# A change to a kernel

A Trainium2 kernel in raw Bass. Each change is traced through the code before it is run; then its result is given, and at the end why.

## The inputs

From the reference program:

~~~python
D_MODEL = 1024
BATCH = 1
SEQ = 256
DEPTH = 2
DEC_BATCH = 8
DEC_SEQ = 4
PAST_LEN = 2048
PAGE_SIZE = 128
RET_HEADS = 8
RET_DK = 64
RET_DV = 128
GLA_HEADS = 4
GLA_DK = 128
GLA_DV = 256
GLA_GATE_RANK = 16
GLA_GATE_NORM = 16.0
RWKV_HEADS = 16
RWKV_HD = 64
RWKV_W = RWKV_HEADS * RWKV_HD
RWKV_DECAY_RANK = 64
RWKV_A_RANK = 64
RWKV_GATE_RANK = 128
RWKV_GN_EPS = 64e-5
D_FF = 2816
N_EXPERTS = 8
TOP_K = 2
N_BRANCH = 3
CHUNK = 64
ROPE_BASE = 10000.0
EPS = 1e-6
RET_PROJ = 2 * RET_HEADS * RET_DK + 2 * RET_HEADS * RET_DV
GLA_PROJ = 2 * GLA_HEADS * GLA_DK + 2 * GLA_HEADS * GLA_DV + GLA_GATE_RANK
RWKV_PROJ = 3 * RWKV_W + RWKV_DECAY_RANK + RWKV_A_RANK + RWKV_GATE_RANK
MERGE_COLS = N_BRANCH * D_MODEL
IN_COLS = RET_PROJ + GLA_PROJ + RWKV_PROJ + MERGE_COLS
kernel_name = 'hybrid_retention_rwkv7_gla_decoder_step'
~~~

The reference program's inputs, by name, type and shape:

~~~text
x_prompt: float32 [1, 256, 1024]
x_sample: float32 [8, 4, 1024]
state_ret: float32 [2, 8, 8, 64, 128]
state_gla: float32 [2, 8, 4, 128, 256]
state_rwkv: float32 [2, 8, 16, 64, 64]
state_shift: float32 [2, 8, 3328]
norm_mix: float32 [2, 1024]
norm_ffn: float32 [2, 1024]
w_in: float32 [2, 1024, 12560]
gla_gk_up: float32 [2, 16, 512]
gla_gk_bias: float32 [2, 512]
gla_norm_w: float32 [2, 256]
rwkv_mu: float32 [2, 3328]
rwkv_w0: float32 [2, 1024]
rwkv_w_up: float32 [2, 64, 1024]
rwkv_a0: float32 [2, 1024]
rwkv_a_up: float32 [2, 64, 1024]
rwkv_g_up: float32 [2, 128, 1024]
rwkv_kk_scale: float32 [2, 1024]
rwkv_ka: float32 [2, 1024]
rwkv_rk: float32 [2, 16, 64]
rwkv_ln_w: float32 [2, 1024]
rwkv_ln_b: float32 [2, 1024]
w_branch: float32 [2, 3, 1024, 1024]
w_out: float32 [2, 1024, 1024]
ffn_w1: float32 [1, 1024, 2816]
ffn_w3: float32 [1, 1024, 2816]
ffn_w2: float32 [1, 2816, 1024]
moe_router: float32 [1, 1024, 8]
moe_w1: float32 [1, 8, 1024, 2816]
moe_w3: float32 [1, 8, 1024, 2816]
moe_w2: float32 [1, 8, 2816, 1024]
norm_final: float32 [1024]
~~~

## The kernel

This version passes the check below. Parts that the changes do not touch are left out, as marked.

~~~python
from contextlib import ExitStack, contextmanager
import numpy as np
import concourse.bass as bass
from concourse import mybir
F32 = mybir.dt.float32
U32 = mybir.dt.uint32
U8 = mybir.dt.uint8
ALU = mybir.AluOpType
ACT = mybir.ActivationFunctionType
D = 1024
DEPTH = 2
NP = 256
NB, NT = 8, 4
NS = NB * NT
T = NP + NS
TILE = 128
PAST = 2048
KT = D // 128
# ... lines 19 to 26 left out
NE = 8
CAP = 88
FIXED = NE - 1
# ... lines 30 to 130 left out
class Signals:
    def __init__(self, nc, phase):
        self.nc, self.phase, self.sems = nc, phase, {}
    def __call__(self, name):
        if name not in self.sems:
            self.sems[name] = self.nc.alloc_semaphore(name=f"{self.phase}_{name}")
# ... lines 137 to 140 left out
        sig = Signals(nc, name)
        with nc.Block() as block:
            yield block, sig
def rep(ap, axis, n):
    shape = list(ap.shape)
    return ap.unsqueeze(axis).to_broadcast(shape[:axis] + [n] + shape[axis:])
def wide(ap, n):
    return ap.to_broadcast(list(ap.shape[:-1]) + [n])
def build(nc, xT_in, w_mix, w_lora, w_rank, w_gkup, vec_in, vecf_in, router_in, w_ff, s_ret, s_gla, s_rw,
# ... lines 150 to 152 left out
    xT = sb("xT", [128, KT, T])
# ... lines 154 to 169 left out
    psum = nc.alloc_psum_tensor("psum", [128, 8 * 512], F32)
    bank = [psum[:, 512 * i:512 * i + 512] for i in range(8)]
    def cst(name):
        o, n = TABLE_AT[name]
        return table[:, o:o + n]
    ident, ones, headones, eye64 = cst("ident"), cst("ones"), cst("headones"), cst("eye64")
# ... lines 176 to 191 left out
    def grant(eng, *sems, by=1):
        for sem in sems:
            eng.sem_inc(sem, by)
# ... lines 195 to 249 left out
        before = STREAM[p - 1][1] if p else 0
# ... lines 251 to 299 left out
    def retention(nc, block, sig, layer, projected):
# ... lines 301 to 335 left out
        def _(pe):
            pe.wait_ge(projected("bank_free"), 3 * RING)
            with pe.Fori(0, PAIRS) as i:
# ... lines 339 to 356 left out
                nc.tensor.transpose(B[4][0:NS, 256:384], kr[:, SAMPLE], ident).then_inc(sig("kT"), 1)
# ... lines 358 to 453 left out
        def _(dve):
            grant(dve, sig("y"))
            with dve.Fori(0, PAIRS) as i:
# ... lines 457 to 460 left out
                nc.vector.tensor_tensor(c2[:, 1, :], B[1][:, 0:T], cst("ksin"), ALU.mult).then_inc(sig("cs"), 1)
# ... lines 462 to 480 left out
                nc.vector.tensor_tensor(kseq[0:NS], rep(ktokS[0:NS].rearrange("p h d -> p (h d)"), 1, NB),
                                        wide(cst("inseq")[0:NS].unsqueeze(2), 128), ALU.mult).then_inc(sig("kseq"), 1)
# ... lines 483 to 499 left out
    def gated_linear(nc, block, sig, layer, retained):
# ... lines 501 to 557 left out
        def _(pe):
# ... lines 559 to 577 left out
            def square_sum(i):
                pe.wait_ge(sig("o"), 2 * i + 2)
                pe.wait_ge(sig("stS"), NB * i + NB)
                for h in range(2):
                    last = mm(B[2][:, 0:T], ones, osq[:, h, :], start=(h == 0), stop=(h == 1))
                last.then_inc(sig("ss"), 1)
            def values_to_tokens(i):
                if i:
                    pe.wait_ge(sig("ln"), i)
                for t in range(2):
                    for h in range(2):
                        transpose(B[2][:, 256 * t + 128 * h:][:, 0:128], v(i, h)[:, 128 * t:128 * t + 128], ident)
                for h in range(2):
                    for r in range(4):
                        last = mm(B[3][NS * r:NS * r + NS, 128 * h:128 * h + 128], v(i, h)[:, SAMPLE], ident,
                                  start=True, stop=True)
                last.then_inc(sig("vT"), 1)
            def keys_to_tokens(i):
                pe.wait_ge(sig("kend"), i + 1)
                for t in range(3):
                    last = transpose(B[4][:, 128 * t:128 * t + 128], kend[:, 128 * t:128 * t + 128], ident)
# ... lines 599 to 604 left out
            def output(i, h):
# ... lines 606 to 612 left out
                mm(ob[:, SAMPLE], vtokS[0:NS, f], attS[0:NS, :], start=True, stop=False)
# ... lines 614 to 620 left out
            def sample_states(i):
                pe.wait_ge(sig("kseq"), i + 1)
                pe.wait_ge(sig("fin"), i + 1)
                for n in range(2):
                    for r in range(4):
                        rows = slice(NS * r, NS * r + NS)
# ... lines 627 to 630 left out
            for i in range(GLA_H):
                for L in range(NL):
                    scores(i, L)
                    rw(4)
                    if L == 1 and i:
                        square_sum(i - 1)
# ... lines 637 to 648 left out
            square_sum(GLA_H - 1)
        @block.scalar
        def _(act):
# ... lines 652 to 692 left out
            grant(act, sig("row"), by=2)
# ... lines 694 to 721 left out
        def _(dve):
# ... lines 723 to 738 left out
            def scale_keys(i):
# ... lines 740 to 743 left out
                tt(copies(kend[:, NP:]), rep(k(i)[:, SAMPLE], 1, 4), rep(fend[:, SAMPLE], 1, 4),
# ... lines 745 to 751 left out
            def take(i, L):
# ... lines 753 to 755 left out
                if L == 0:
# ... lines 757 to 760 left out
                    tt(attS[0:NS], ps[0:NS, 256:288], ident[0:NS, 0:NS], ALU.mult)
                    tt(att, both, rep(ident, 1, 2), ALU.mult).then_inc(sig("att"), 1)
                else:
                    dve.wait_ge(sig("att"), NL * i + L)
                    mask = level_mask(LEVELS[L - 1])
                    if LEVELS[L - 1] <= 2:
                        pred(attS[0:NS], mask[0:NS, 0:NS], ps[0:NS, 256:288])
                    pred(att, rep(mask, 1, 2), both).then_inc(sig("att"), 1)
# ... lines 769 to 775 left out
            def sequence_keys(i):
                dve.wait_ge(sig("ktok"), i + 1)
                tt(kseq, rep(ktokS, 1, 2), wide(cst("inseq4").unsqueeze(2), 128), ALU.mult).then_inc(sig("kseq"), 1)
# ... lines 779 to 801 left out
            grant(dve, sig("mixed"), sig("step"), by=2)
# ... lines 803 to 836 left out
    def rwkv(nc, block, sig, layer):
# ... lines 838 to 863 left out
        P1, P2, W, XX, P3, E = bank[0:6]
        LORA_W, LORA_A, LORA_G = P1, P2, P3
        SIDE_BANK = bank[6], bank[7]
# ... lines 867 to 870 left out
        TILES = (0, 0), (1, 1), (0, 1), (1, 0)
        nlev = len(LEVELS64) - 1
        keep64 = cst("keep64")
# ... lines 874 to 914 left out
        def _(pe):
# ... lines 916 to 940 left out
            def scores(i):
# ... lines 942 to 947 left out
                for n, src in enumerate((bt, kt)):
                    for cp in range(2):
                        for h, r in TILES:
# ... lines 951 to 954 left out
            def scores_rest(i):
# ... lines 956 to 960 left out
                for cp in range(2):
                    for h, r in TILES:
# ... lines 963 to 965 left out
                for h, g in TILES:
                    mm(half(BY_HEAD2[h], g)[:, 2 * CH:2 * CH + GT], half(at_rt, h)[:, 0, window(g)],
                       half(bt, h)[:, group(g)], start=True, stop=True)
                for h, g in TILES:
                    mm(half(BY_HEAD2[h], g)[:, 3 * CH:3 * CH + 2 * GT].rearrange("p (m s) -> p m s", m=2),
                       half(bt, h)[:, window(g)], half(at_rt, h)[:, :, group(g)], start=True, stop=True)
                for h, g in TILES:
                    mm(half(BY_HEAD2[h], g)[:, 3 * CH + 2 * GT:3 * CH + 3 * GT], half(kt, h)[:, window(g)],
                       half(at_rt, h)[:, 0, group(g)], start=True, stop=True)
                for h, g in TILES:
                    last = mm(half(BY_HEAD2[h], g)[:, 3 * CH + 3 * GT:4 * CH], half(kt, h)[:, window(g, NS)],
                              half(at_rt, h)[:, 1, group(g)], start=True, stop=True)
                last.then_inc(sig("X_init_ps"), 1)
            def to_tokens(out, name, *sources):
                for n, src in enumerate(sources):
                    last = nc.tensor.transpose(out[:, 128 * n:128 * n + 128], src, ident)
# ... lines 982 to 1025 left out
            def right_side(i):
# ... lines 1027 to 1041 left out
                for b in range(NB // 2):
                    for h, g in TILES:
# ... lines 1044 to 1046 left out
            def key_value(i):
# ... lines 1048 to 1051 left out
                for cp in range(2):
                    for r, h in TILES:
# ... lines 1054 to 1066 left out
            def carry(i):
# ... lines 1068 to 1073 left out
                for cp in range(2):
                    for r, h in TILES:
# ... lines 1076 to 1078 left out
            def output_early(i):
                for cp in range(2):
                    for r, h in TILES:
                        mm(unit(half(OUT[r], h), 2 * cp + r), half(vtok, r)[:, 2 * cp + h], half(PkPr, r)[:, 2 * cp + h, 1],
                           start=(cp == 0), stop=False)
                for cp in range(2):
                    for r, h in TILES:
# ... lines 1086 to 1088 left out
                for g, h in TILES:
# ... lines 1090 to 1095 left out
            def sample_state(i):
                pe.wait_ge(sig("Q"), i + 1)
                pe.wait_ge(sig("seq"), i + 1)
                for b in range(NB // 2):
                    for g, h in TILES:
# ... lines 1101 to 1184 left out
        def _(act):
            cp = ACT.Copy
            def ac(out, in_, func, **kw):
                return nc.scalar.activation(out, in_, func, **kw)
# ... lines 1189 to 1197 left out
            def gates(i):
# ... lines 1199 to 1204 left out
                nc.scalar.preload_act_table_set("natural_log_exp_and_others")
# ... lines 1206 to 1284 left out
        def _(dve):
            tt, stt, ts = nc.vector.tensor_tensor, nc.vector.scalar_tensor_tensor, nc.vector.tensor_scalar
            pred, copy = nc.vector.copy_predicated, nc.vector.tensor_copy
            def then(ins, name, n):
                ins.then_inc(sig(name), 1)
                dve.wait_ge(sig(name), n)
# ... lines 1291 to 1326 left out
            def to_chunk_end(i):
                dve.wait_ge(sig("eend"), i + 1)
                for n, (src, dst) in enumerate(((bt, bh), (kt, kh))):
                    tt(chunks(dst), chunks(src), wide(eend[:, 0:4].unsqueeze(2), CH), ALU.mult)
                    last = tt(bk[:, :, NS * n:NS * n + GT].rearrange("p g (b t) -> p g b t", t=NT),
# ... lines 1332 to 1334 left out
            def decayed_states(i):
# ... lines 1336 to 1341 left out
                tt(dgm, rep(eye64, 1, 3), wide(edec[i % 2][:, 1:4].unsqueeze(2), CH), ALU.mult).then_inc(sig("dgm"), 1)
# ... lines 1343 to 1347 left out
            def clear_inverse(i):
                copy(X, rep(eye64, 1, 6))
                copy(XT, rep(eye64, 1, 6)).then_inc(sig("eye"), 1)
            def start_inverse(i):
                dve.wait_ge(sig("X_init_ps"), i + 1)
                dve.wait_ge(sig("eye"), i + 1)
                pred(by_head(X), rep(first_mask, 2, 2), SCORES2[:, :, 0:3 * CH].rearrange("p h (c s) -> p c h s", c=3))
                copy(AT[:, 4:6, 0:GT], SCORES2[:, :, 3 * CH:3 * CH + GT]).then_inc(sig("X"), 1)
                pred(Po, rep(sample_mask[3], 1, 2), SCORES2[:, :, 3 * CH + GT:3 * CH + 2 * GT]).then_inc(sig("Po"), 1)
                pred(XT[:, 4:6, 0:GT], rep(sample_mask[0], 1, 2), SCORES2[:, :, 3 * CH:3 * CH + GT])
                pred(Pk[:, :, 0:GT], rep(sample_mask[2], 1, 2), SCORES2[:, :, 3 * CH + 2 * GT:3 * CH + 3 * GT])
                dve.wait_ge(sig("Po"), i + 1)
                pred(Po, rep(sample_mask[4], 1, 2), SCORES2[:, :, 3 * CH + 3 * GT:4 * CH]).then_inc(sig("Ps"), 1)
                dve.wait_ge(sig("AT"), i + 1)
                pred(by_head(XT[:, 0:4]), rep(rep(mask64(1), 1, 2), 1, 2), score_units(0, 0)).then_inc(sig("XT"), 1)
            def mask_scores(i):
                tt(by_head(bPb[:, :, 1]), score_units(0, 1), rep(rep(cst("causal64"), 1, 2), 1, 2), ALU.mult)
                tt(PkPr.rearrange("p (c h) m s -> p c h (m s)", h=2),
                   SCORES[:, :, 2 * 128:4 * 128].rearrange("p h (c x) -> p c h x", c=2),
                   rep(rep(cst("strict_causal64"), 1, 2), 1, 2), ALU.mult).then_inc(sig("Pk"), 1)
            def level(i, n):
                dve.wait_ge(sig("X_ps"), i * nlev + n + 1)
                if n == 0:
                    pred(XT[:, 4:6, 0:GT], rep(sample_mask[1], 1, 2), u(W[:, 6 * CH:8 * CH], 2)[:, :, 0:GT])
                if n < nlev - 1:
                    pred(X[:, 0:4], rep(mask64(LEVELS64[n + 1], True), 1, 4), u(XX[:, 0:NP], 4))
                pred(XT[:, 0:4], rep(mask64(LEVELS64[n + 1]), 1, 4), u(XX[:, NP:2 * NP], 4)).then_inc(sig("X"), 1)
            def sequence_keys(i):
                dve.wait_ge(sig("ktok"), i + 1)
                tt(bkseq.rearrange("p b h s -> p b (h s)"), rep(ktok[:, 4:6].rearrange("p h s -> p (h s)"), 1, NB // 2),
                   wide(cst("ingroup").unsqueeze(2), 2 * CH), ALU.mult).then_inc(sig("seq"), 1)
# ... lines 1379 to 1431 left out
            copy(Po, rep(eye64[:, GT:2 * GT], 1, 2)).then_inc(sig("padded"), 1)
            dve.wait_ge(sig("padded"), 1)
            then(copy(Pk[:, :, NS:NS + GT], rep(eye64[:, 0:GT], 1, 2)), "padded", 2)
# ... lines 1435 to 1490 left out
    def mix_out(nc, block, sig, layer, delta):
# ... lines 1492 to 1495 left out
        SUM, OUT, DOWN, LG = bank[7], bank[4:7], bank[4:6], bank[0]
# ... lines 1497 to 1515 left out
        def _(pe):
            def logits(k):
# ... lines 1518 to 1520 left out
                last = nc.tensor.matmul(LG[0:NE, 0:T], router[:, k, :], xT[:, k, :], start=(k == 0), stop=(k == KT - 1))
                if k == KT - 1:
                    last.then_inc(sig("logits"), 1)
            for n in range(2 * RING):
# ... lines 1525 to 1529 left out
                for k in range(KT):
                    if n == 1:
                        pe.wait_ge(delta("y"), k + 1)
                    mm = nc.tensor.matmul(bank[n % 4][:, 0:T], ring[:, n % RING, k, :], x[k], start=(k == 0),
# ... lines 1534 to 1548 left out
            nc.tensor.matmul(SUM[:, 0:T], ones, sqacc, start=True, stop=False)
            if not dense:
                logits(5)
            pe.wait_ge(sig("square"), KT)
            nc.tensor.matmul(SUM[:, 0:T], ones, sq[:, 1, :], start=False, stop=True).then_inc(sig("sum"), 1)
# ... lines 1554 to 1556 left out
            if dense:
                for n in range(UP_SLABS):
# ... lines 1559 to 1562 left out
                    for k in range(KT):
                        if n == 0:
                            pe.wait_ge(sig("normed"), k + 1)
                        mm = nc.tensor.matmul(bank[n % 4][:, 0:T], ring[:, n % RING, k, :], hT[:, k, :],
                                              start=(k == 0), stop=(k == KT - 1))
                    mm.then_inc(slab_done, 1)
                for m in range(KT):
                    if m >= 2:
                        pe.wait_ge(sig("mixed"), KT + m - 1)
                    for c in range(3):
# ... lines 1573 to 1576 left out
                        slab_products(pe, j % RING, DOWN[m % 2][:, 0:T], hid, n=6 if c == 2 else KT, k0=KT * c, last=FT)
        @block.scalar
        def _(act):
            ac = nc.scalar.activation
            def square(n):
                act.wait_ge(sig("mixed"), n + 1)
                if n % KT >= 2:
                    act.wait_ge(sig("summed"), n - 1 - n // KT)
                ac(sq[:, n % 2, :], xT[:, n % KT, :], ACT.Square).then_inc(sig("square"), 1)
            for m in range(KT):
# ... lines 1587 to 1589 left out
                ac(gate[:, m % 2, :], bank[2 * m % 4][:, 0:T], ACT.Sigmoid).then_inc(sig("gate"), 1)
            nc.scalar.preload_act_table_set("natural_log_exp_and_others")
            for k in range(KT):
                square(k)
            act.wait_ge(sig("sum"), 1)
            ac(lnv, SUM[:, 0:T], ACT.Ln, scale=1.0 / D, bias=eps).then_inc(sig("lnv"), 1)
            act.wait_ge(sig("lnv"), 1)
            ac(rs, lnv, ACT.Exp, scale=-0.5).then_inc(sig("rs"), 1)
            if dense:
                for f in range(FT):
# ... lines 1600 to 1602 left out
                    ac(act1[:, f % 2, :], bank[2 * f % 4][:, 0:T], ACT.Silu).then_inc(sig("silu"), 1)
                for k in range(KT):
                    square(KT + k)
        @block.vector
        def _(dve):
            tt, stt = nc.vector.tensor_tensor, nc.vector.scalar_tensor_tensor
            def add_slab(n, src):
                tt(xT[:, n % KT, :], xT[:, n % KT, :], src, ALU.add).then_inc(sig("mixed"), 1)
            def add_square(n):
                dve.wait_ge(sig("square"), n + 1)
# ... lines 1613 to 1617 left out
            if not dense:
                tt(router[:, :, :], router[:, :, :], wide(vec[:, V_FFN:V_FFN + KT].unsqueeze(2), NE),
                   ALU.mult).then_inc(sig("router"), 1)
            for m in range(KT):
# ... lines 1622 to 1624 left out
                tt(part[:, m % 2, :], bank[n % 4][:, 0:T], gate[:, m % 2, :], ALU.mult).then_inc(sig("part"), 1)
# ... lines 1626 to 1632 left out
            if dense:
                dve.wait_ge(sig("rs"), 1)
                for k in range(KT):
                    stt(out=hT[:, k, :], in0=xT[:, k, :], scalar=vec[:, V_FFN + k:V_FFN + k + 1], in1=rs, op0=ALU.mult,
                        op1=ALU.mult).then_inc(sig("normed"), 1)
                for f in range(FT):
# ... lines 1639 to 1641 left out
                    tt(hid[:, f, :], bank[n % 4][:, 0:T], act1[:, f % 2, :], ALU.mult).then_inc(sig("product"), 1)
                for m in range(KT):
                    dve.wait_ge(slab_done, FF0 + UP_SLABS + 3 * m + 3)
                    add_slab(KT + m, DOWN[m % 2][:, 0:T])
# ... lines 1646 to 1648 left out
        return rs
    def experts(nc, block, sig, layer, merge, rs):
        w = Work()
        w.at = 8 * T
        htok, htok2 = w(2, D), w(2, 128)
# ... lines 1654 to 1660 stand in the diff
        before, ctlf = w(MAXP, NE), w(MAXP + 1)
        pick = w(2, 3, CAP)
        gather, gated = w(3, CAP), w(3, CAP)
        scatter = w(T)
        hg, hid = w(KT, CAP), w(FT, CAP)
        act1, oT, otok = w(2, CAP), w(2, CAP), w(2, 128)
        lnv = w(T)
        sq = hid.rearrange("p f c -> p (f c)")[:, 0:4 * T].rearrange("p (n t) -> p n t", n=4)
        down_ring = proj[:, :, :].rearrange("p n t -> p (n t)")[:, 0:6 * D].rearrange("p (s k n) -> p s k n", s=6, k=KT)
# ... lines 1670 to 1676 stand in the diff
        def passes(eng):
            eng.wait_ge(sig("ctl"), 1)
            return eng.value_load(ctl[0:1, MAXP:MAXP + 1], min_val=1, max_val=MAXP)
        def count(p, per, k):
            i, done = p
            return i * per + (done * per + k)
# ... lines 1683 to 1685 left out
        def _(sp):
            def freed_up(p, n):
                if n >= RING:
                    return count(p, FF_SLABS, FF0 + n - RING + 1)
                return count(p, FF_SLABS, FF0 - FF_SLABS + max(range(n, UP_SLABS, RING)) + 1)
            def load_up(p, e, n):
                load_ff_slab(sp, e, n, n % RING, freed_up(p, n))
            def load_down(p, e, d):
                if d >= DRING:
                    sp.wait_ge(slab_done, count(p, FF_SLABS, FF0 + UP_SLABS + d - DRING + 1))
                else:
                    sp.wait_ge(slab_done, count(p, FF_SLABS, FF0 - DRING + d + 1))
# ... lines 1698 to 1710 left out
            with sp.Fori(0, rest) as i:
                e = sp.value_load(ctl[0:1, bass.ds(i, 1)], min_val=0, max_val=NE)
                following = sp.value_load(ctl[0:1, bass.ds(i + 1, 1)], min_val=0, max_val=NE)
# ... lines 1714 to 1734 left out
        def _(pe):
            mm = nc.tensor.matmul
            def logits_to_tokens():
                pe.wait_ge(sig("lgn"), 1)
                for i in range(2):
                    nc.tensor.transpose(LT[:, NE * i:NE * i + NE], lgn[0:NE, 128 * i:128 * i + 128], ident[0:NE, 0:NE])
                for r in range(4):
                    mm(LT[NS * r:NS * r + NS, 2 * NE:3 * NE], lgn[0:NE, SAMPLE], ident[0:NE, 0:NE], start=True, stop=True)
                for i in range(2):
                    mm(LT[:, NE * (3 + i):NE * (4 + i)], rs[0:1, 128 * i:128 * i + 128], ones[0:1, 0:NE], start=True,
                       stop=True)
                for r in range(4):
                    last = mm(LT[NS * r:NS * r + NS, 5 * NE:6 * NE], rs[0:1, SAMPLE], ones[0:1, 0:NE], start=True,
                              stop=True)
                last.then_inc(sig("lt"), 1)
            def tokens(i):
                for k in range(KT):
                    last = nc.tensor.transpose(bank[2 + 2 * i + k // 4][:, 128 * (k % 4):128 * (k % 4) + 128],
                                               xT[:, k, 128 * i:128 * i + 128], ident)
                last.then_inc(sig("htok_ps"), 1)
            def sample_tokens():
                for k in range(KT):
                    r = k % 4
                    last = mm(bank[6][NS * r:NS * r + NS, 128 * (k // 4):128 * (k // 4) + 128], xT[:, k, SAMPLE], ident,
                              start=True, stop=True)
# ... lines 1760 to 1778 stand in the diff
            def gather_tokens(n):
                pe.wait_ge(sig("picked"), n)
                for j in range(2):
                    for r in range(4):
                        rows = slice(NS * r, NS * r + NS)
                        mm(HG[r][:, CAP * j:CAP * j + CAP], htok2[rows, j, :], gather[rows, 2, :], start=(j == 0), stop=False)
                for r in range(4):
                    for j in range(2):
                        k = 4 * j + r
                        for i in range(2):
                            for c in range(2):
                                last = mm(HG[r][64 * c:64 * c + 64, CAP * j:CAP * j + CAP],
# ... lines 1791 to 1793 left out
            def up(p, n, turn):
# ... lines 1795 to 1799 left out
                pe.wait_ge(sig("w3_free" if n % 2 else "w1_free"), turn * (RING // 2) + count(p, FT, n // 2 + 1))
                if n in (2, 3):
                    pe.wait_ge(sig("oT"), count(p, KT, n - 1))
                narrow_products(pe, s, bank[n % 4][:, 0:CAP], hg)
            def scatter_matrix(p):
                pe.wait_ge(sig("gated"), count(p, 1, 1))
                pe.wait_ge(sig("w3_free"), count(p, FT, FT + 1))
                for i, (a, n) in enumerate(TILES):
                    last = nc.tensor.transpose(SC[0:CAP, a:a + n], gated[0:n, i, :], ident[0:n, 0:n])
                last.then_inc(sig("scatter_ps"), 1)
            def down(p, t, m):
                i, done = p
                pe.wait_ge(sig("oT"), t * 2 + count(p, KT, m + 1))
                for c in range(3):
# ... lines 1814 to 1816 left out
                    for k in range(n):
                        for h in range(2):
                            last = mm(DOWN[m][64 * h:64 * h + 64, 0:CAP], down_ring[:, d, k, 64 * h:64 * h + 64],
                                      hid[:, KT * c + k, :], start=(KT * c + k == 0), stop=(KT * c + k == FT - 1))
                    last.then_inc(slab_done, 1)
            def add_up(p, t, m):
                if m == 0:
# ... lines 1824 to 1833 stand in the diff
                with pe.Fori(0, UP_SLABS // RING) as g:
                    for n in range(RING):
                        up(p, n, g)
# ... lines 1837 to 1851 stand in the diff
                last = mm(SUM[:, 0:T], ones, sq[:, k % 4, :], start=(k == 0), stop=(k == KT - 1))
                last.then_inc(sig("summed"), 1)
            logits_to_tokens()
            for i in range(2):
# ... lines 1856 to 1862 stand in the diff
            keep_busy(1, bank[3])
            with pe.Fori(0, FIXED) as i:
                expert((i, 0))
            rest = passes(pe)
# ... lines 1867 to 1883 stand in the diff
            ac, cp = nc.scalar.activation, ACT.Copy
            def silu(p, f):
                act.wait_ge(slab_done, count(p, FF_SLABS, FF0 + 2 * f + 1))
                if f == 0:
                    settle(act)
                act.wait_ge(sig("w3_free"), count(p, FT, f + 1))
                ac(act1[:, f % 2, :], bank[2 * f % 4][:, 0:CAP], ACT.Silu).then_inc(sig("w1_free"), 1)
            def take_down(p, m):
                act.wait_ge(slab_done, count(p, FF_SLABS, FF0 + UP_SLABS + 3 * m + 3))
                ac(oT[:, m % 2, :], DOWN[m % 2][:, 0:CAP], cp).then_inc(sig("oT"), 1)
            def take_scatter(p):
                act.wait_ge(sig("scatter_ps"), count(p, 1, 2))
                act.wait_ge(sig("sc_ps"), count(p, KT, 2))
# ... lines 1897 to 1918 stand in the diff
                    ac(htok[:, i, 512 * b:512 * b + 512], bank[2 + 2 * i + b], cp)
# ... lines 1920 to 1926 stand in the diff
                expert((i, 0))
            rest = passes(act)
# ... lines 1929 to 1943 stand in the diff
            act.wait_ge(sig("lnv"), 1)
            ac(lgn, lnv, ACT.Exp, scale=-0.5).then_inc(sig("rs"), 1)
        @block.vector
        def _(dve):
            tt, ts, stt = nc.vector.tensor_tensor, nc.vector.tensor_scalar, nc.vector.scalar_tensor_tensor
            copy, reduce = nc.vector.tensor_copy, nc.vector.tensor_reduce
            steps = [0]
            def then(ins):
                steps[0] += 1
                ins.then_inc(sig("route"), 1)
                dve.wait_ge(sig("route"), steps[0])
            def flat(x):
                return x.rearrange("p c i -> p (c i)")
# ... lines 1957 to 1962 stand in the diff
            dve.wait_ge(sig("lt"), 1)
            then(copy(lg, LT[:, 0:3 * NE].rearrange("p (i e) -> p i e", i=3)))
            for i in range(3):
                last = nc.vector.max(best[:, i, :], lg[:, i, :])
# ... lines 1967 to 1969 left out
            tt(ex, best[:, :, 1], best[:, :, 0], ALU.subtract).then_inc(sig("dif"), 1)
            dve.wait_ge(sig("dif"), 1)
            then(copy(idx, pick8))
            choice = idx[:, :, 0:2].rearrange("p i c -> p c i")
# ... lines 1974 to 1980 stand in the diff
            then(ts(over, RANK[:, 0:3 * NE].rearrange("p (i e) -> p i e", i=3), float(CAP), 1e6, ALU.is_ge, ALU.mult))
            then(tt(place_of, over, RANK[:, 0:3 * NE].rearrange("p (i e) -> p i e", i=3), ALU.add))
            for c in range(2):
                last = tt(placed[:, c], hot[:, c], place_of, ALU.mult)
            then(last)
            then(reduce(flat(slot), placed.rearrange("p c i e -> p (c i) e"), mybir.AxisListType.X, ALU.add))
            then(tt(slot, slot, base, ALU.add))
            copy(total, RANK[:, 3 * NE:4 * NE])
# ... lines 1989 to 1996 stand in the diff
                    dve.wait_ge(sig("hg_ps"), done + (r + 1))
                    last = tt(hg[:, r::4, :], HG[r][:, 0:2 * CAP].rearrange("p (j n) -> p j n", j=2),
                              column_of(vec[:, V_FFN + r:V_FFN + KT:4], CAP), ALU.mult)
                last.then_inc(sig("hg"), 1)
# ... lines 2001 to 2005 left out
            then(ts(npass, total, float(CAP), None, ALU.is_gt))
            for c in range(2, -(-T // CAP)):
                then(ts(more, total, float(CAP * c), None, ALU.is_gt))
                then(tt(npass, npass, more, ALU.add))
            then(nc.vector.tensor_tensor_scan(end, cst("ones")[:, 0:NE], npass, 0.0, ALU.mult, ALU.add))
            then(tt(first, end, npass, ALU.subtract))
            then(stt(out=first, in0=first, scalar=float(NE - 1), in1=cst("iota8"), op0=ALU.add, op1=ALU.subtract))
            then(ts(first, first, float(CAP), -1e6, ALU.mult, ALU.add))
            then(ts(over, over, 1e-6, 0.5, ALU.mult, ALU.is_gt))
            then(tt(over, over, rep(first, 1, 3), ALU.mult))
            for c in range(2):
                last = tt(more_of[:, c], hot[:, c], over, ALU.mult)
# ... lines 2018 to 2020 left out
            then(tt(before, rep(end, 1, MAXP), wide(cst("passno").unsqueeze(2), NE), ALU.is_le))
            then(reduce(ctlf[:, 0:MAXP], before, mybir.AxisListType.X, ALU.add))
            then(ts(ctlf[:, 0:MAXP], ctlf[:, 0:MAXP], 1.0, float(NE), ALU.add, ALU.min))
            then(ts(ctlf[:, MAXP:], end[:, NE - 1:], 1.0, None, ALU.add))
            copy(ctl[:, :], ctlf).then_inc(sig("ctl"), 1)
            def choose(p, f):
                if f == 2:
                    equal().then_inc(sig("pick"), 1)
                elif f == 3:
                    dve.wait_ge(sig("pick"), count(p, 5, 1))
                    tt(pick.rearrange("p c i n -> p (c i) n"), pick.rearrange("p c i n -> p (c i) n"),
                       column_of(flat(gate2), CAP), ALU.mult).then_inc(sig("pick"), 1)
                elif f == 4:
                    dve.wait_ge(sig("pick"), count(p, 5, 2))
                    dve.wait_ge(sig("scatter_ps"), count(p, 1, 1))
                    tt(gated, pick[:, 0], pick[:, 1], ALU.add).then_inc(sig("gated"), 1)
                elif f == 5:
                    ts(slot, slot, float(-CAP), None, ALU.add).then_inc(sig("pick"), 1)
                elif f == 6:
                    dve.wait_ge(sig("pick"), count(p, 5, 3))
                    equal().then_inc(sig("pick"), 1)
                elif f == 7:
                    dve.wait_ge(sig("pick"), count(p, 5, 4))
                    dve.wait_ge(sig("hg_ps"), count(p, 4, 4))
                    tt(gather, pick[:, 0], pick[:, 1], ALU.add).then_inc(sig("pick"), 1)
                elif f == 8:
                    dve.wait_ge(sig("pick"), count(p, 5, 5))
                    tt(gather, gather, column_of(weight, CAP), ALU.mult).then_inc(sig("picked"), 1)
# ... lines 2049 to 2055 stand in the diff
                    if f == 0:
                        settle(dve)
                    dve.wait_ge(sig("w1_free"), count(p, FT, f + 3))
                    tt(hid[:, f, :], bank[(2 * f + 1) % 4][:, 0:CAP], act1[:, f % 2, :],
                       ALU.mult).then_inc(sig("w3_free"), 1)
                    choose(p, f)
# ... lines 2062 to 2069 stand in the diff
            with dve.Fori(0, rest) as i:
                expert((i, FIXED))
            LAST = rest * KT + FIXED * KT
# ... lines 2073 to 2079 stand in the diff
                    op1=ALU.mult).then_inc(sig("normed"), 1)
    def project_in(nc, block, sig, layer):
        kept = Kept()
        w = Work()
        w.at = kept.end
# ... lines 2085 to 2089 left out
        SUM, GK, LORA = bank[7], bank[4], bank[5:7]
        Z = bank[4:8]
        first = layer == 0
        @block.sync
        def _(sp):
            if first:
                sp.dma_start(table[:, 0:FRONT], table_in[:, 0:FRONT]).then_inc(sig("front"), 16)
                for k in range(0, KT, 2):
                    sp.dma_start(xT[:, k:k + 2, :], xT_in[:, k:k + 2, :]).then_inc(sig(f"x{k}"), 16)
# ... lines 2099 to 2114 left out
        def _(pe):
# ... lines 2116 to 2119 left out
            mm(SUM[:, 0:T], ones, sqacc, start=True, stop=True).then_inc(sig("sum"), 1)
# ... lines 2121 to 2131 left out
            for n in range(3 * RING):
# ... lines 2133 to 2135 left out
                slab_products(pe, n % RING, bank[n % 4][:, 0:T], hT)
# ... lines 2137 to 2145 left out
        def _(act):
            ac, cp = nc.scalar.activation, ACT.Copy
            def evacuate(n, func=cp):
                act.wait_ge(slab_done, slabs_before(layer, S_RET) + n + 1)
                ac(proj[:, n, :], bank[n % 4][:, 0:T], func).then_inc(sig("bank_free"), 1)
            nc.scalar.preload_act_table_set("natural_log_exp_and_others")
            if first:
                for k in range(KT):
# ... lines 2154 to 2156 left out
                    ac(sq[:, k % 2, :], xT[:, k, :], ACT.Square).then_inc(sig("square"), 1)
            act.wait_ge(sig("sum"), 1)
            ac(lnv, SUM[:, 0:T], ACT.Ln, scale=1.0 / D, bias=eps).then_inc(sig("lnv"), 1)
# ... lines 2160 to 2188 left out
            nc.scalar.preload_act_table_set("natural_log_exp_and_others")
        @block.vector
        def _(dve):
# ... lines 2192 to 2196 left out
            if first:
                for k in range(KT):
                    dve.wait_ge(sig("square"), k + 1)
# ... lines 2200 to 2210 left out
            for k in range(KT):
                stt(out=hT[:, k, :], in0=xT[:, k, :], scalar=vec[:, V_MIX + k:V_MIX + k + 1], in1=rs, op0=ALU.mult,
# ... lines 2213 to 2226 left out
            for h in range(GLA_H):
                nc.vector.tensor_tensor_scan(kept.cum[:, h, :], cst("keep"), la[:, h, :], 0.0, ALU.mult, ALU.add)
# ... lines 2229 to 2243 left out
def kernel(**inputs):
# ... lines 2245 to 2292 left out
    toks = np.concatenate([a["x_prompt"][0], a["x_sample"].reshape(NS, D)])
    arrays = {
        "xT": toks.T.reshape(KT, 128, T).transpose(1, 0, 2),
        "w_mix": w_mix, "w_lora": w_lora, "w_rank": w_rank, "w_gkup": a["gla_gk_up"], "vec": vec,
        "vecf": feat(a["norm_final"]), "router": a["moe_router"][0].reshape(KT, 128, NE).transpose(1, 0, 2),
# ... lines 2298 to 2328 left out
~~~

## The check

Each version is built for the chip and then run in the instruction-level simulator with its race detector on. The run must end, and the outputs must be finite and agree with the reference within bounds. A version can fail by a data race, a semaphore race, a deadlock, NaN or inf, wrong values, a read of memory that it has not written, or a refusal by the build. The simulator fills memory that was never written with NaN and refuses most reads of bytes that still belong to an earlier tile. The race detector takes semaphore waits and drains, with what follows from them, as order. Queue order serves between TensorE's matmuls and transposes, except in the row-tile case below; on another engine it does not order a compute instruction's write after an earlier compute instruction's read, whatever the distance. It also counts as data races, when nothing orders them, two engines on one PSUM bank and 32-partition quadrant, reads included; two matmuls from different row tiles of one tiling mode into one bank and quadrant; and two Pool instructions in which different Q7 cores both read or both write the same 16 partitions, the cores being counted from each operand's start partition. A wait on an engine's compute instruction covers its earlier compute instructions. Most reads of SBUF or PSUM bytes last written under another tensor's name are refused, padding included.

## Change 1, to the kernel above

~~~diff
--- before.py
+++ after.py
@@ -1654,7 +1654,7 @@
         slot, base, gate2, weight = w(2, 3), w(2, 3), w(2, 3), w(3)
         lgn = w(T)
         lg, best, pick8 = w(3, NE), w(3, NE), w(3, NE).bitcast(U32)
-        idx, hot, member, place_of, over = w(3, NE), w(2, 3, NE), w(3, NE), w(3, NE), w(3, NE)
+        idx, hot, member, place_of, over = w(3, NE), w(2, 3, NE), w(5, NE), w(3, NE), w(3, NE)
         placed, more_of, extra = w(2, 3, NE), w(2, 3, NE), w(2, 3)
         ex, den = w(3), w(3)
         total, npass, more, end, first = w(NE), w(NE), w(NE), w(NE), w(NE)
@@ -1670,7 +1670,8 @@
         DRING = 6
         down_in = [sig(f"down_in{s}") for s in range(DRING)]
         LG, LT, RANK = bank[0], bank[1], bank[0][:, 0:4 * NE]
-        HG, SC, DOWN, OTOK, ADD, SUM = bank[4:8], bank[1], bank[2:4], bank[6], bank[7], bank[0]
+        HG, SC, DOWN, SUM = bank[4:8], bank[1], bank[2:4], bank[0]
+        OTOK, ADD = (bank[6], bank[4]), (bank[7], bank[5])
         FF0 = slabs_before(layer, len(STREAM))
         FREED = 4, 5, 6, 7, 0, 1, 2, 3
         TILES = ((0, 128), (128, 128), (256, 32))
@@ -1760,19 +1761,13 @@
                 last.then_inc(sig("htok_ps"), 1)
             def ranks():
                 pe.wait_ge(sig("member"), 1)
-                for i in range(3):
-                    o = RANK[:, NE * i:NE * i + NE]
-                    for j in range(i):
-                        mm(o, ones, member[:, j, :], start=(j == 0), stop=False)
-                    if i < 2:
-                        mm(o, cst("strict"), member[:, i, :], start=(i == 0), stop=True)
+                mm(RANK, cst("strict"), member[:, 0:4, :], start=True, stop=False)
+                mm(RANK[:, NE:4 * NE], ones, rep(member[:, 0, :], 1, 3), start=False, stop=False)
+                mm(RANK[:, 2 * NE:4 * NE], ones, rep(member[:, 1, :], 1, 2), start=False, stop=False)
                 for r in range(4):
-                    mm(RANK[NS * r:NS * r + NS, 2 * NE:3 * NE], cst("strict")[0:NS, 0:NS], member[0:NS, 2, :], start=False,
-                       stop=True)
-                for j in range(3):
-                    n = TILES[j][1]
-                    last = mm(RANK[:, 3 * NE:4 * NE], ones[0:n], member[0:n, j, :], start=(j == 0), stop=(j == 2))
-                last.then_inc(sig("rank"), 1)
+                    mm(RANK[NS * r:NS * r + NS, 2 * NE:3 * NE], cst("strict")[0:NS, 0:NS], member[0:NS, 4, :], start=False,
+                       stop=False)
+                mm(RANK[:, 3 * NE:4 * NE], ones[0:NS], member[0:NS, 4, :], start=False, stop=True).then_inc(sig("rank"), 1)
             def keep_busy(n, unused):
                 for k in range(n):
                     mm(unused[:, 0:T], ones, xT[:, k, :], start=True, stop=True)
@@ -1824,10 +1819,10 @@
                     pe.wait_ge(sig("hg"), count(p, 1, 2))
                 pe.wait_ge(sig("otok"), t * 2 + count(p, KT, m + 1))
                 pe.wait_ge(sig("added"), t * 2 + count(p, KT, m + 1))
-                mm(ADD[:, 0:T], otok[0:CAP, m % 2, :], scatter[0:CAP, :], start=True, stop=True).then_inc(sig("sc_ps"), 1)
+                mm(ADD[m][:, 0:T], otok[0:CAP, m, :], scatter[0:CAP, :], start=True, stop=True).then_inc(sig("sc_ps"), 1)
             def to_tokens(p, t, m):
-                pe.wait_ge(sig("oT"), t * 2 + count(p, KT, m + 2))
-                nc.tensor.transpose(OTOK[0:CAP, 0:128], oT[:, (m + 1) % 2, :], ident).then_inc(sig("otok_ps"), 1)
+                pe.wait_ge(sig("oT"), t * 2 + count(p, KT, m + 3))
+                nc.tensor.transpose(OTOK[m][0:CAP, 0:128], oT[:, m, :], ident).then_inc(sig("otok_ps"), 1)
             def expert(p):
                 pe.wait_ge(sig("hg"), count(p, 1, 1))
                 settle(pe)
@@ -1837,15 +1832,17 @@
                 for n in range(UP_SLABS // RING * RING, UP_SLABS):
                     up(p, n, 0)
                 scatter_matrix(p)
-                pe.wait_ge(sig("otok"), count(p, KT, 1))
-                pe.wait_ge(sig("added"), count(p, KT, 1))
+                pe.wait_ge(sig("otok"), count(p, KT, 2))
+                pe.wait_ge(sig("added"), count(p, KT, 2))
                 gather_tokens(count(p, 1, 2))
                 pe.wait_ge(sig("w3_free"), count(p, FT, FT + 2))
                 settle(pe)
                 with pe.Fori(0, KT // 2) as t:
                     for m in range(2):
                         down(p, t, m)
+                    for m in range(2):
                         add_up(p, t, m)
+                    for m in range(2):
                         to_tokens(p, t, m)
             def square_sum(k):
                 pe.wait_ge(sig("square"), k + 1)
@@ -1856,7 +1853,7 @@
                 tokens(i)
             ranks()
             sample_tokens()
-            keep_busy(5, bank[7])
+            keep_busy(3, bank[7])
             pe.wait_ge(sig("htok"), 1)
             gather_tokens(1)
             pe.wait_ge(sig("zeroed"), 1)
@@ -1867,17 +1864,11 @@
             with pe.Fori(0, rest) as i:
                 expert((i, FIXED))
             LAST = rest * KT + FIXED * KT
-            pe.wait_ge(sig("otok"), LAST + 1)
-            pe.wait_ge(sig("added"), LAST + 1)
-            mm(ADD[:, 0:T], otok[0:CAP, 0, :], scatter[0:CAP, :], start=True, stop=True).then_inc(sig("sc_ps"), 1)
-            pe.wait_ge(sig("oT"), LAST + 2)
-            nc.tensor.transpose(OTOK[0:CAP, 0:128], oT[:, 1, :], ident).then_inc(sig("otok_ps"), 1)
-            for k in range(3):
-                square_sum(k)
-            pe.wait_ge(sig("otok"), LAST + 2)
-            pe.wait_ge(sig("added"), LAST + 2)
-            mm(ADD[:, 0:T], otok[0:CAP, 1, :], scatter[0:CAP, :], start=True, stop=True).then_inc(sig("sc_ps"), 1)
-            for k in range(3, KT):
+            for m in range(2):
+                pe.wait_ge(sig("otok"), LAST + (m + 3))
+                pe.wait_ge(sig("added"), LAST + (m + 1))
+                mm(ADD[m][:, 0:T], otok[0:CAP, m, :], scatter[0:CAP, :], start=True, stop=True).then_inc(sig("sc_ps"), 1)
+            for k in range(KT):
                 square_sum(k)
         @block.scalar
         def _(act):
@@ -1897,22 +1888,24 @@
                 ac(scatter[0:CAP, :], SC[0:CAP, 0:T], cp)
             def take_tokens(p, m):
                 act.wait_ge(sig("otok_ps"), count(p, KT, m + 1))
-                ac(otok[0:CAP, (m + 1) % 2, :], OTOK[0:CAP, 0:128], cp).then_inc(sig("otok"), 1)
+                ac(otok[0:CAP, m % 2, :], OTOK[m % 2][0:CAP, 0:128], cp).then_inc(sig("otok"), 1)
             def expert(p):
+                nc.scalar.preload_act_table_set("silu_and_others")
                 for f in range(FT):
                     silu(p, f)
                 nc.scalar.preload_act_table_set("natural_log_exp_and_others")
-                for m in range(KT):
+                for m in range(0, KT, 2):
                     take_down(p, m)
-                    if m == 1:
+                    take_down(p, m + 1)
+                    if m == 0:
                         take_scatter(p)
                     take_tokens(p, m)
+                    take_tokens(p, m + 1)
             def square(k):
                 if k >= 4:
                     act.wait_ge(sig("summed"), k - 3)
                 ac(sq[:, k % 4, :], xT[:, k, :], ACT.Square).then_inc(sig("square"), 1)
-            grant(act, sig("w1_free"), sig("oT"), by=2)
-            grant(act, sig("otok"))
+            grant(act, sig("w1_free"), sig("oT"), sig("otok"), by=2)
             for i in range(2):
                 act.wait_ge(sig("htok_ps"), i + 1)
                 for b in range(2):
@@ -1920,7 +1913,6 @@
                 if i == 0:
                     act.wait_ge(sig("dif"), 1)
                     ac(ex, ex, ACT.Exp).then_inc(sig("exp"), 1)
-            nc.scalar.preload_act_table_set("silu_and_others")
             act.wait_ge(sig("htok_ps"), 3)
             ac(htok2, bank[6][:, 0:256].rearrange("p (j n) -> p j n", j=2), cp).then_inc(sig("htok"), 1)
             with act.Fori(0, FIXED) as i:
@@ -1929,15 +1921,11 @@
             with act.Fori(0, rest) as i:
                 expert((i, FIXED))
             LAST = rest * KT + FIXED * KT
-            act.wait_ge(sig("added"), LAST + 1)
+            act.wait_ge(sig("added"), LAST + 2)
             settle(act)
-            for k in range(2):
-                square(k)
-            act.wait_ge(sig("otok_ps"), LAST + 1)
-            ac(otok[0:CAP, 1, :], OTOK[0:CAP, 0:128], cp).then_inc(sig("otok"), 1)
-            for k in range(2, KT):
+            for k in range(KT):
                 if k >= KT - 2:
-                    act.wait_ge(sig("added"), LAST + (k - KT + 4))
+                    act.wait_ge(sig("added"), LAST + (k - KT + 5))
                 square(k)
             act.wait_ge(sig("summed"), KT)
             ac(lnv, SUM[:, 0:T], ACT.Ln, scale=1.0 / D, bias=eps).then_inc(sig("lnv"), 1)
@@ -1957,6 +1945,7 @@
             def equal():
                 return tt(pick.rearrange("p c i n -> p (c i) n"), rep(cst("column"), 1, 6), column_of(flat(slot), CAP),
                           ALU.is_equal)
+            then(nc.vector.memset(member, 0.0))
             dve.wait_ge(merge("logits"), 1)
             dve.wait_ge(merge("rs"), 1)
             tt(lgn[0:NE], LG[0:NE, 0:T], rs[0:NE], ALU.mult).then_inc(sig("lgn"), 1)
@@ -1974,7 +1963,8 @@
             for c in range(2):
                 last = tt(hot[:, c], rep(cst("iota8"), 1, 3), column_of(idx[:, :, c], NE), ALU.is_equal)
             then(last)
-            tt(member, hot[:, 0], hot[:, 1], ALU.add).then_inc(sig("member"), 1)
+            tt(member[:, 0:2], hot[:, 0, 0:2], hot[:, 1, 0:2], ALU.add)
+            tt(member[:, 4], hot[:, 0, 2], hot[:, 1, 2], ALU.add).then_inc(sig("member"), 1)
             ts(base, choice, float(CAP), None, ALU.mult)
             copy(weight, LT[:, 3 * NE:6 * NE:NE])
             dve.wait_ge(sig("rank"), 1)
@@ -1989,8 +1979,9 @@
             then(equal())
             then(tt(gather, pick[:, 0], pick[:, 1], ALU.add))
             tt(gather, gather, column_of(weight, CAP), ALU.mult).then_inc(sig("picked"), 1)
-            nc.vector.memset(oT[:, 1, :], 0.0)
-            nc.vector.memset(otok[:, 0, :], 0.0)
+            grant(dve, sig("w3_free"), sig("added"), by=2)
+            grant(dve, sig("scatter_ps"))
+            nc.vector.memset(otok, 0.0)
             nc.vector.memset(scatter, 0.0).then_inc(sig("zeroed"), 1)
             def take_gathered(done):
                 for r in range(4):
@@ -2049,7 +2040,7 @@
             def add_up(p, m):
                 dve.wait_ge(sig("sc_ps"), count(p, KT, m + 1))
                 k = (m - 2) % KT
-                tt(xT[:, k, :], xT[:, k, :], ADD[:, 0:T], ALU.add).then_inc(sig("added"), 1)
+                tt(xT[:, k, :], xT[:, k, :], ADD[m % 2][:, 0:T], ALU.add).then_inc(sig("added"), 1)
             def expert(p):
                 for f in range(FT):
                     dve.wait_ge(slab_done, count(p, FF_SLABS, FF0 + 2 * f + 2))
@@ -2062,8 +2053,6 @@
                 take_gathered(count(p, 4, 4))
                 for m in range(KT):
                     add_up(p, m)
-            grant(dve, sig("w3_free"), by=2)
-            grant(dve, sig("added"), sig("scatter_ps"))
             with dve.Fori(0, FIXED) as i:
                 expert((i, 0))
             rest = passes(dve)
@@ -2073,7 +2062,7 @@
             for m in range(2):
                 dve.wait_ge(sig("sc_ps"), LAST + (m + 1))
                 settle(dve)
-                tt(xT[:, KT - 2 + m, :], xT[:, KT - 2 + m, :], ADD[:, 0:T], ALU.add).then_inc(sig("added"), 1)
+                tt(xT[:, KT - 2 + m, :], xT[:, KT - 2 + m, :], ADD[m][:, 0:T], ALU.add).then_inc(sig("added"), 1)
             dve.wait_ge(sig("rs"), 1)
             for k in range(KT):
                 stt(out=hT[:, k, :], in0=xT[:, k, :], scalar=vecf[:, k:k + 1], in1=lgn, op0=ALU.mult,
~~~

### Trace

1. The diff, in order.
- `member` grows from `w(3, NE)` to `w(5, NE)`, 64 bytes more per partition.
- `OTOK` becomes banks 6 and 4, and `ADD` becomes banks 7 and 5.
- `ranks()` writes all 32 columns of `RANK` (bank 0) with merged matmuls and one `start=True`.
- `add_up` and `to_tokens` on PE index `ADD[m]`, `OTOK[m]`, `otok[m]`, `oT[m]`; the `oT` wait moves from m+2 to m+3.
- `expert` on PE waits for 2 rather than 1 on `otok` and `added`, and splits the m loop in three.
- `keep_busy(5)` becomes 3.
- The PE tail becomes a two-trip loop followed by all the square sums.
- ACT: pairwise `take_down` and `take_tokens`, `take_scatter` at m=0, the Silu table preload inside `expert`, `otok` granted 2, and a tail without its extra `otok` copy.
- DVE: a memset of `member`, split member adds, earlier grants (`added` now 2), a memset of all of `otok`, and per-m `ADD` reads.

2. Ranks. Slots 0 and 1 of `member` hold the two prompt tiles, 2 and 3 stay zero, and 4 holds the samples.
- `mm(RANK, cst("strict"), member[:, 0:4, :], start=True...)` gives S·m0, S·m1, 0, 0. It sets the written bits on all 32 columns.
- `ones`·m0 is added to columns 8:32, and `ones`·m1 to columns 16:32.
- The samples add S·m4 to columns 16:24 in four column strips, and `ones[0:NS]` counts m4 in columns 24:32.

So tile 1 gets m0's total, the samples get both totals, and the last eight columns get the grand total, as before. By the Trainium skill's PSUM page, a matmul without the first flag adds where the bit is set, so one start is enough. Only the last matmul carries `stop=True`; the same page finds no observable effect of that flag on hardware. The sums are right.

3. Who writes `member` before PE reads it? `then(nc.vector.memset(member, 0.0))` completes before the next DVE instruction, since `then` waits on `route`. The adds fill slots 0, 1 and 4, and the second increments `member`, which also covers the first. Slots 2 and 3 are initialised. The memset now precedes the waits on `merge`. The lines laying out that earlier phase's work area are left out, so an overlap cannot be settled there.

4. Number the passes p and let a = 8p+2t+m. `otok` starts with a grant of 2 from `grant(act, sig("w1_free"), sig("oT"), sig("otok"), by=2)`. `take_tokens` number a brings it to a+3. `added` starts with 2 in the same way, and DVE's add number a brings it to a+3.

5. First trip, p=0, t=0. `down` 0 and 1 need `oT` ≥ 1 and 2, which the grant meets. Adds 0 and 1 need `otok` and `added` ≥ 1 and 2, which the grants meet. They read the zeroed `otok` and `scatter`, after PE's wait on `zeroed`. `to_tokens` 0 and 1 need `oT` ≥ 3 and 4, meaning `take_down` 0 and 1 have run. ACT's `take_scatter` needs `sc_ps` ≥ 2, so both adds with the old scatter are done. No cycle arises.

6. Middle trip, p=0, t=1: a=2. The add needs `otok` ≥ 3, met by `take_tokens` 0, which ACT issues after the scatter copy. It also needs `added` ≥ 3, met when DVE has read `ADD[0]` for add 0. Can ACT overwrite `otok[0]` early? `take_tokens` 2 waits for `otok_ps` ≥ 3, from a transpose behind add 2 on PE. The skill's TensorE page states that matmuls complete in program order, so that read is finished. `oT[0]` is likewise rewritten only after `take_tokens` 0 waited for its transpose.

7. Bank reuse. `OTOK` in 6 and 4 and `ADD` in 7 and 5 share banks with `HG`. The m=0 add waits for `hg` count(p, 1, 2), which DVE increments after reading all four `HG` banks. In the new order that wait precedes every write of the pair. Next pass, `gather_tokens` follows `otok` ≥ 8p+2 and `added` ≥ 8p+2. Those are the numbers of the last read in the pass before: a=8p-1 gives 8p+2. The separation holds.

8. Grants moved up on DVE. `w3_free` is now granted before the control computation. Does that let PE overwrite bank 1 or 0 early? PE's first pass starts with `pe.wait_ge(sig("hg"), count(p, 1, 1))`. That increment follows DVE's `then` waits, and they cover its `LT` and `RANK` reads. `scatter_ps` still has one granted unit, and PE's first increment needs `gated`. Nothing opens here.

9. Tail. LAST = rest·8 + 7·8, which is 8 times the number of passes. With rest = 1, LAST = 64. After all passes:
- `otok` = 2 + 64 = 66, that is LAST+2.
- `added` = 2 + 64 = 66, that is LAST+2.

PE then runs `pe.wait_ge(sig("otok"), LAST + (m + 3))`. At m=0 it asks for 67. By step 4's count, the token copy needed is number 62, which brings `otok` to 65, or LAST+1.

10. Can anything still lift `otok` to 67? The old tail held an ACT copy `ac(otok[0:CAP, 1, :], ...).then_inc(sig("otok"), 1)`; the diff removes it. The printed increments left are the grant and `take_tokens`. A hidden increment would contradict the old version: its grant of 1 plus LAST copies met `LAST + 1` exactly, and the removed copy supplied `LAST + 2`. A larger `rest` raises count and wait equally, so the shortfall of one stays.

11. The other engines at that point. PE has issued neither final add, so `sc_ps` stays at LAST = 64, and DVE stands at `dve.wait_ge(sig("sc_ps"), LAST + (m + 1))` for 65. ACT passes `added` ≥ 66, squares k = 0 to 3, then needs `summed` ≥ 1 at k=4. PE's square sums lie behind its blocked wait. All three stand still, and none of them can raise `otok`.

12. Remaining places. The `otok` memset covers both halves that adds 0 and 1 read, and `to_tokens` 0 and 1 wait until `take_down` 0 and 1 have written `oT`, so dropping the `oT` memset exposes no unwritten read. ACT's final squares of slabs 6 and 7 wait for LAST+3 and LAST+4 on `added`, matching DVE's last two adds. Only the `otok` constant disagrees.

13. Weighing. Overlap of the early memset is a possibility that rests on unseen lines, and the operand forms of the merged rank matmuls are a smaller doubt. The tail wait is certain on every schedule: it asks for LAST+3 where the counter ends at LAST+2. The forecast is a hang at the end of the expert phase, with PE waiting on `otok`.

Verdict before the run: it deadlocks (chance of passing: 3 in 100).

### Result

The version deadlocked.

~~~text
DeadlockException: Deadlock detected!
simulate(): machine quiescent with 7 timeline(s) still parked — deadlock:
  The program has branches, so an instruction said to be still to come may never run.
  Core 0: PE is stuck at I-19274 (RegisterAlu, just before kernel.py:1870): moe_otok (Sem229) is 66 and must be >= 67. Everything found on this core that adds to it has run; ACT I-19800 (Activation, kernel.py:1891) is the last in program order.
  Core 0: ACT is stuck at I-19814 (Activation, kernel.py:1907): moe_summed (Sem234) is 0 and must be >= 1. PE I-19285 (Matmult, kernel.py:1849) would add 1, but comes 5 instructions after I-19274, where PE is stuck; 7 more instructions would add to it.
  Core 0: SP is stuck at I-18153 (DMACopy, kernel.py:1728): moe_normed (Sem212) is 0 and must be >= 2. DVE I-20453 (TensorScalarPtr, kernel.py:2068) would add 1, but comes 5 instructions after I-20445, where DVE is stuck; 7 more instructions would add to it.
  Core 0: PL is stuck at I-20474 (EventSemaphore, just before kernel.py:140): barrier_Pool_Activation_PE_DVE_SP_gather (Sem96) is 0 and must be >= 4. SP I-20471 (Drain) would add 1, but comes 16 instructions after I-18153, where SP is stuck; 7 more instructions would add to it.
  Core 0: DVE is stuck at I-20445 (EventSemaphore, just before kernel.py:2065): moe_sc_ps (Sem231) is 64 and must be >= 65. PE I-19276 (Matmult, kernel.py:1870) would add 1, but comes 1 instruction after I-19274, where PE is stuck; 1 more instruction would add to it.
~~~

## Trying a fix

Step 9 found it: `moe_otok` 66 is LAST+2 with LAST 64, against the 67 that `LAST + (m + 3)` asks at m=0. The stuck `moe_sc_ps` and `moe_summed` follow from PE. The repair must ask LAST+1 and LAST+2, the counts of the last two token copies.

~~~diff
--- before.py
+++ after.py
@@ -1866,5 +1866,5 @@
             LAST = rest * KT + FIXED * KT
             for m in range(2):
-                pe.wait_ge(sig("otok"), LAST + (m + 3))
+                pe.wait_ge(sig("otok"), LAST + (m + 1))
                 pe.wait_ge(sig("added"), LAST + (m + 1))
                 mm(ADD[m][:, 0:T], otok[0:CAP, m, :], scatter[0:CAP, :], start=True, stop=True).then_inc(sig("sc_ps"), 1)
~~~

Both waits are now reachable, and each still covers the copy that its matmul reads: copy 62 raises `otok` to 65, copy 63 to 66. The two adds then lift `added` to LAST+3 and LAST+4, which the ACT squares of slabs 6 and 7 await. No memory is added. The remaining risk is a race or a wrong value that the hang hid, perhaps in the merged rank matmuls or the early `member` memset; it looks small. Chance of passing: 90 in 100.

The patched version passed the check.

The pass confirms that both tail waits are met, each after the copy that its matmul reads, and that the hang hid no further fault that this check reports; the patched version was not run on a chip. The patch cures the fault: the two final adds now run, and the waits add no order beyond what those reads need. It gives up no part of the change.

## Why change 1 failed

The deciding rule, that a `wait_ge` above the final value of a counter that only rises never passes, comes from the code and the message. Before the change, the smaller grant, the LAST copies of the passes and the tail's own ACT copy together supplied exactly what the two tail waits asked. A chip would hang too: the Trainium skill's page on debugging hangs names unsatisfiable semaphore waits as a cause.

The trace in hindsight. The forecast of a deadlock was right. Steps 9 to 11 decided it and hold, and step 9's assumed rest = 1 agrees with the run.

The patched version's pass settles, for the simulator, the doubts over the merged rank matmuls and the early memset of `member`; its overlap with earlier buffers rested on left-out lines. The pass also bears out steps 5 to 8 there; on a chip they are not run.

To carry over. When a change alters the grant, the increments or the waited-for counts of a semaphore that only rises, recompute the counter's final value and compare it with every wait on it, including each wait's added constant.
